# A change to a kernel

A Trainium2 kernel in Tile for eight cores. Each change is traced through the code before it is run; then its result is given, and at the end why.

## The inputs

From the reference program:

~~~python
D_MODEL = 1024
BATCH = 1
SEQ = 2048
DEPTH = 2
GRID_W = 64
CTX_LEN = 256
HEAD_DIM = 64
BLOCK_Q = 128
ROPE_THETA = 10000.0
EPS = 1e-6
NEG_INF = -1e30
A_HEADS = 8
A_KV_HEADS = 2
B_HEADS = 8
NA_ROWS = 8
NA_COLS = 16
C_HEADS = 4
D_HEADS = 8
D_KV_HEADS = 2
D_WINDOW = 128
MIX_EVEN = (A_HEADS + B_HEADS) * HEAD_DIM
MIX_ODD = C_HEADS * 2 * HEAD_DIM + D_HEADS * HEAD_DIM
EVEN_SPLITS = (A_HEADS * HEAD_DIM, A_KV_HEADS * HEAD_DIM, A_KV_HEADS * HEAD_DIM,
               B_HEADS * HEAD_DIM, B_HEADS * HEAD_DIM, B_HEADS * HEAD_DIM, MIX_EVEN)
ODD_SPLITS = (C_HEADS * 2 * HEAD_DIM, C_HEADS * 2 * HEAD_DIM, C_HEADS * 2 * HEAD_DIM,
              D_HEADS * HEAD_DIM, D_KV_HEADS * HEAD_DIM, D_KV_HEADS * HEAD_DIM, MIX_ODD)
IN_EVEN = sum(EVEN_SPLITS)
IN_ODD = sum(ODD_SPLITS)
N_EVEN = (DEPTH + 1) // 2
N_ODD = DEPTH // 2
SCALE = HEAD_DIM ** -0.5
kernel_name = 'hybrid_prefix_dit_block'
_drawn_inputs = setup_float32
def setup_float32(seed: int = 0) -> dict:
    key = jax.random.key(0)
    ks = jax.random.split(key, 17)
    f32 = jnp.float32
    def nrm(k, shape, s):
        return jax.random.normal(k, shape, f32) * s
    return {
        'x': nrm(ks[0], (BATCH, SEQ, D_MODEL), 1.0),
        'c': nrm(ks[1], (BATCH, D_MODEL), 1.0),
        'ctx': nrm(ks[2], (BATCH, CTX_LEN, D_MODEL), 1.0),
        'c_ctx': nrm(ks[3], (D_MODEL,), 1.0),
        'w_mod': nrm(ks[4], (DEPTH, D_MODEL, 3 * D_MODEL), 0.5 * D_MODEL ** -0.5),
        'b_mod': nrm(ks[5], (DEPTH, 3 * D_MODEL), 0.02),
        'w_in_even': nrm(ks[6], (N_EVEN, D_MODEL, IN_EVEN), D_MODEL ** -0.5),
        'w_out_even': nrm(ks[7], (N_EVEN, MIX_EVEN, D_MODEL), MIX_EVEN ** -0.5),
        'a_q_norm': 1.0 + nrm(ks[8], (N_EVEN, HEAD_DIM), 0.02),
        'a_k_norm': 1.0 + nrm(ks[9], (N_EVEN, HEAD_DIM), 0.02),
        'b_rpb': nrm(ks[10], (N_EVEN, B_HEADS, 2 * NA_ROWS - 1, 2 * NA_COLS - 1), 0.1),
        'w_in_odd': nrm(ks[11], (N_ODD, D_MODEL, IN_ODD), D_MODEL ** -0.5),
        'w_out_odd': nrm(ks[12], (N_ODD, MIX_ODD, D_MODEL), MIX_ODD ** -0.5),
        'c_lambda': nrm(ks[13], (N_ODD, 4, HEAD_DIM), 0.1),
        'c_subln': 1.0 + nrm(ks[14], (N_ODD, 2 * HEAD_DIM), 0.02),
        'd_sinks': nrm(ks[15], (N_ODD, D_HEADS), 0.5),
        'final_norm': 1.0 + nrm(ks[16], (D_MODEL,), 0.02),
    }
def setup_float32(seed=0):
    import zlib
    import numpy as np
    out = dict(_drawn_inputs(seed))
    spreads = {}
    factors = {'ctx': 3.459,
     'b_mod': 4.96,
     'a_q_norm': 8.0,
     'a_k_norm': 8.0,
     'b_rpb': 42.059,
     'c_lambda': 8.0,
     'c_subln': 37.469,
     'd_sinks': 64.0,
     'final_norm': 8.107}
    for name, (base, spread) in spreads.items():
        noise = np.random.default_rng([zlib.crc32(name.encode()), seed]).standard_normal(out[name].shape)
        drawn = base * np.exp(spread * noise) if base else spread * noise
        out[name] = jnp.asarray(drawn.astype(out[name].dtype))
    for name, factor in factors.items():
        out[name] = (out[name] * factor).astype(out[name].dtype)
    return out
def setup_inputs():
    return {k: jnp.asarray(v).astype(jnp.bfloat16) for k, v in setup_float32(0).items()}
~~~

## The kernel

This version passes the check below. Parts that the changes do not touch are left out, as marked.

~~~python
import numpy as np
import ml_dtypes
import concourse.bass as bass
from concourse import bass_isa, mybir
from concourse.kernels.custom_comms.mesh import tile_mesh_allgather_device, tile_mesh_alltoall_device
F32, BF = mybir.dt.float32, mybir.dt.bfloat16
AF = mybir.ActivationFunctionType
ALU = mybir.AluOpType
AX = mybir.AxisListType
RG = [list(range(8))]
NT = 288
EPS = 1e-6
# ... lines 13 to 34 left out
def _tables():
# ... lines 36 to 51 left out
    for vi, (edge, b) in enumerate(var):
        for w, (c0, n) in enumerate(GRP):
# ... lines 54 to 81 left out
def kernel(tc, ins, outs):
# ... lines 83 to 91 left out
    V, S, G, T = nc.vector, nc.scalar, nc.gpsimd, nc.tensor
    import contextlib
    with contextlib.ExitStack() as st:
        P1 = st.enter_context(tc.sbuf_pool(name="p1", bufs=1))
        PW = st.enter_context(tc.sbuf_pool(name="pw", bufs=1))
        P2 = st.enter_context(tc.sbuf_pool(name="p2", bufs=2))
        PP = st.enter_context(tc.sbuf_pool(name="pp", bufs=3))
        PS = st.enter_context(tc.psum_pool(name="ps", bufs=2))
# ... lines 100 to 110 left out
        def s_tile():
            return PS.tile([128, 1024], F32, name="s_ps", tag="s")
# ... lines 113 to 116 left out
        def jb_tile():
            return PA.tile([128, 1024], BF, name="jb_ps", tag="a")
        def body(safe):
            pin[0] = False
            def wload(src, c0, n, tag, after=None):
                t = PW.tile([128, 8, n], BF, name=tag + "_w", tag=tag)
                if after is not None:
# ... lines 124 to 129 left out
                return t
            def dup(ap):
                return bass.AP(ap.tensor, ap.offset, [[0, 1], [0, 2], [1, 64]])
            ident_ = P1.tile([128, 128], BF, name="ident")
            cstT = P1.tile([128, cst_np.shape[1] - 128], BF, name="cstT")
            small = P1.tile([22, 128], BF, name="small")
            gain = P1.tile([2, 128], BF, name="gain")
            nc.sync.dma_start(out=small[0:8, :], in_=ins["c"][0, :].rearrange("(a b) -> a b", a=8))
            nc.sync.dma_start(out=small[8:16, :], in_=ins["c_ctx"][:].rearrange("(a b) -> a b", a=8))
            nc.sync.dma_start(out=small[16:22, :], in_=ins["b_mod"][:, :].rearrange("l (j b) -> (l j) b", j=3))
            nc.sync.dma_start(out=ident_[:], in_=cst_d[:, 0:128])
            wm = [P1.tile([128, 8, 384], BF, name=f"wm{l}", tag=("r0", "r3")[l]) for l in range(2)]
            nc.sync.dma_start(out=wm[0][:], in_=ins["w_mod"][0].rearrange("(k p) n -> p k n", p=128))
            xc = PW.tile([128, 3, 1024], BF, name="xc", tag="x4")
            xin, cin = xc[:, 0:2, :], xc[0:32, 2, :]
            for t in range(2):
                nc.sync.dma_start(out=xin[:, t], in_=ins["x"][0, 128 * t:128 * t + 128, :])
            nc.sync.dma_start(out=cin, in_=ins["ctx"][0])
            rope = P1.tile([128, 2, NT], F32, name="rope")
            nc.sync.dma_start(out=rope[:], in_=rope_d[bass.ds(pid, 1)].rearrange("o p a t -> p (o a) t"))
            for i, nm in enumerate(("a_q_norm", "a_k_norm")):
                nc.sync.dma_start(out=gain[i:i + 1, :].rearrange("o (a b) -> o a b", a=2), in_=dup(ins[nm][0, :]))
            zr = P1.tile([1, 560], BF, name="zr")
            G.memset(zr[:], 0.0)
            nc.sync.dma_start(out=zr[0:1, 48:48 + 465], in_=ins["b_rpb"][0, 0].rearrange("a b -> (a b)").unsqueeze(0))
            we = ins["w_in_even"][0]
            ident = ident_[:, :]
            blk = cstT[:, 0:128]
            ones = cstT[:, 128:256]
            perm = cstT[:, 256:384]
            trilo = cstT[:, 384:512]
            triup = cstT[:, 512:640]
            eps = P1.tile([128, 1], F32, name="eps")
            G.memset(eps[:], EPS)
            scq = P1.tile([128, 1], F32, name="scq")
            G.memset(scq[0:64, :], 0.125)
            G.memset(scq[64:128, :], 1.0)
            mhalf = P1.tile([128, 8], F32, name="mhalf")
            G.memset(mhalf[:], -0.5)
            S.preload_act_table_set("natural_log_exp_and_others")
            rcs = P1.tile([128, 64], F32, name="rcs")
            G.memset(rcs[:], 1.0)
            shc = P1.tile([128, 1], F32, name="shc")
            G.memset(shc[:], -CD_SHIFT)
            smp = jb_tile()
            tr(smp[:, 0:22], small[:, :], ident[0:22, 0:22])
# ... lines 176 to 184 left out
            for l in range(2):
                m_ = P1.tile([128, 8, 6], F32, name=f"mods{l}")
                mods.append(m_)
                modv.append(m_[:].rearrange("p r (j v) -> p (r j) v", j=3))
                sc1.append(P1.tile([128, 8, 2], F32, name=f"sc1{l}"))
# ... lines 190 to 204 left out
            w_aq = wload(we, 0, 512, "x3b", modms[0][0:1, 0, 0:1])
            nc.sync.dma_start(out=rp_d[:].unsqueeze(0), in_=zr[:])
            w_bqk = wload(we, 768, 1024, "x1")
# ... lines 208 to 212 left out
            gp_ = jb_tile()
# ... lines 214 to 216 left out
            V.tensor_copy(out=gq[:, 1:2], in_=gp_[:, 1:2])
            ssx = P1.tile([128, 3], F32, name="ssx")
            G.memset(ssx[:], 1.0)
            pj = [PP.tile([128, 1024], BF, name="pj", tag="p") for _ in range(2)]
            S.activation(out=pj[0][:], in_=xin[:, 0, :], func=AF.Square, accum_out=ssx[:, 0:1])
            V.scalar_tensor_tensor(out=pj[1][:], in0=xin[:, 1, :], scalar=1.0, in1=xin[:, 1, :], op0=ALU.mult, op1=ALU.mult, accum_out=ssx[:, 1:2])
            S.activation(out=pj[0][0:32, :], in_=cin, func=AF.Square, accum_out=ssx[0:32, 2:3])
            rsx = P1.tile([128, 3], F32, name="rsx")
            S.activation(out=rsx[:], in_=ssx[:], func=AF.Ln, scale=1.0 / 1024, bias=eps[:])
            S.activation(out=rsx[:], in_=rsx[:], func=AF.Exp, scale=-0.5)
            dgx = P1.tile([128, 3, 128], BF, name="dgx")
            for t in range(2):
                V.tensor_scalar(out=dgx[:, t, :], in0=ident, scalar1=rsx[:, t:t + 1], scalar2=None, op0=ALU.mult)
            V.tensor_scalar(out=dgx[0:32, 2, 0:32], in0=ident[0:32, 0:32], scalar1=rsx[0:32, 2:3], scalar2=None, op0=ALU.mult)
            keep = tc.keep_in_program_order
            def raw(dst, k0, n):
                for k in range(k0, k0 + n):
                    o = NT * (k - k0)
                    for t in range(2):
# ... lines 236 to 243 stand in the diff
                keep(mm(cp[:, 32 * k:32 * k + 32], cin[:, 128 * k:128 * k + 128], dgx[0:32, 2, 0:32], k == 0, True))
            keep(plus1(0))
            hc0 = P2.tile([128, 8, 32], F32, name="hc0", tag="rs")
            keep(V.tensor_tensor(out=hc0[:], in0=cp[:, 0:256].rearrange("p (k q) -> p k q", k=8), in1=sc1[0][:, :, 1:2].to_broadcast([128, 8, 32]), op=ALU.mult))
            G.tensor_tensor(out=h0[:, :, 256:NT], in0=hc0[:], in1=modv[0][:, 0:8, 1:2].to_broadcast([128, 8, 32]), op=ALU.add)
            for g in range(4):
                sp = a_tile()
                for kk in range(2):
                    k = 2 * g + kk
                    for t in range(2):
                        keep(mm(sp[:, 256 * kk + 128 * t:256 * kk + 128 * t + 128], xin[:, t, 128 * k:128 * k + 128], dgx[:, t, :], kk + t == 0, True))
                for kk in range(2):
                    k = 2 * g + kk
                    if g % 2:
                        keep(S.activation(out=h0[:, k, 0:256], in_=sp[:, 256 * kk:256 * kk + 256], func=AF.Identity, scale=sc1[0][:, k, 0:1], bias=modv[0][:, k, 0:1]))
# ... lines 259 to 268 stand in the diff
                    if k % 2:
                        S.activation(out=h[:, k, 0:256], in_=u[:, k, 0:256], func=AF.Identity, scale=sc1[l][:, k, 0:1], bias=modv[l][:, k, 0:1])
                    else:
                        V.tensor_scalar(out=h[:, k, 0:256], in0=u[:, k, 0:256], scalar1=sc1[l][:, k, 0:1], scalar2=modv[l][:, k, 0:1], op0=ALU.mult, op1=ALU.add)
                hc = P2.tile([128, 8, 32], F32, name="hc", tag="rs")
                V.tensor_tensor(out=hc[:], in0=u[:, :, 256:NT], in1=sc1[l][:, :, 1:2].to_broadcast([128, 8, 32]), op=ALU.mult)
                V.tensor_tensor(out=h[:, :, 256:NT], in0=hc[:], in1=modv[l][:, 0:8, 1:2].to_broadcast([128, 8, 32]), op=ALU.add)
                return h
            def sqk(src, k):
                sq = P2.tile([128, NT], BF, name="sq", tag="sq")
                if k % 2:
                    S.activation(out=sq[:], in_=src[:, k, :], func=AF.Square)
                else:
                    V.tensor_tensor(out=sq[:], in0=src[:, k, :], in1=src[:, k, :], op=ALU.mult)
                return sq
            def proj(lhs, rhs, n, dst, first=True):
                for k in range(8):
                    mm(dst, lhs(k), rhs(k), first and k == 0, k == 7)
            def proj2(w, ca, cb, h, n, dst):
                for k in range(8):
                    mm(dst[0:64, 0:n], w[:, k, ca:ca + 64], h[:, k, 0:n], k == 0, k == 7)
                    mm(dst[64:128, 0:n], w[:, k, cb:cb + 64], h[:, k, 0:n], k == 0, k == 7)
            def normrope(pss, g, e=G):
                R = range(len(pss))
                qg = [P2.tile([128, NT], BF, name="qg", tag="qn") for _ in R]
                sq = [P2.tile([128, NT], BF, name="sqn", tag="sq") for _ in R]
                for i in R:
                    S.activation(out=sq[i][:], in_=pss[i], func=AF.Square)
                    S.activation(out=qg[i][:], in_=pss[i], func=AF.Copy, scale=gq[:, g:g + 1])
                ss, rt = [a_tile() for _ in R], [a_tile() for _ in R]
# ... lines 299 to 301 left out
                rs = [P2.tile([128, NT], F32, name="rsn", tag="rs") for _ in R]
                t1 = [P2.tile([128, NT], F32, name="t1", tag="t1") for _ in R]
                t2 = [P2.tile([128, NT], F32, name="t2", tag="t2") for _ in R]
                for i in R:
                    S.activation(out=rs[i][:], in_=ss[i][:, 0:NT], func=AF.Ln, scale=1.0 / 64, bias=eps[:])
                    e.tensor_tensor(out=t1[i][:], in0=qg[i][:], in1=rope[:, 0, :], op=ALU.mult)
                    V.tensor_tensor(out=t2[i][:], in0=rt[i][:, 0:NT], in1=rope[:, 1, :], op=ALU.mult)
                for i in R:
                    S.activation(out=rs[i][:], in_=rs[i][:], func=AF.Exp, scale=-0.5)
                for i in R:
                    V.tensor_tensor(out=t2[i][:], in0=t1[i][:], in1=t2[i][:], op=ALU.add)
                return list(zip(t2, rs))
            aA = P1.tile([128, UA], BF, name="aA", tag="aA")
            G.memset(aA[:, 0:576], 0.0)
            G.memset(aA[64:65, 0:288], 1.0)
            G.memset(aA[0:1, 288:576], 1.0)
            G.memset(aA[:, 576:UA], 1.0)
            qr = P1.tile([128, 4, NT], BF, name="qr", tag="qr")
            qaug = P1.tile([128, 8, NT], BF, name="qaug", tag="qaug")
            G.memset(qaug[:], 0.0)
            ps = s_tile()
            proj(lambda k: w_akv[:, k, 0:128], lambda k: h0[:, k, :], NT, ps[:, 0:NT])
            pv_ = s_tile()
            proj(lambda k: h0[:, k, 0:128], lambda k: w_akv[:, k, 128:256], 128, pv_[:, 0:128])
# ... lines 326 to 331 stand in the diff
            S.copy(out=aA[:, 576:836].rearrange("p (s e) -> p s e", s=4)[:, :, 0:64], in_=pv_[:, 0:256].rearrange("p (s d) -> p s d", s=4))
            S.copy(out=aA[:, 836:868], in_=pv_[:, 512:544])
            V.tensor_tensor(out=aA[0:64, 0:288], in0=t1[0:64, :], in1=t2[0:64, :], op=ALU.mult)
            V.tensor_tensor(out=aA[64:128, 288:576], in0=t1[64:128, :], in1=t2[64:128, :], op=ALU.mult)
            rA = P1.tile([128, 8, UA], BF, name="rA", tag="r0")
            w_bv = wload(we, 1792, 512, "x3a", aA[0:1, 0:1])
            V.tensor_copy(out=wm[1][0:1, 0, 0:1], in_=aA[0:1, 0:1])
            nc.sync.dma_start(out=wm[1][:], in_=ins["w_mod"][1].rearrange("(k p) n -> p k n", p=128))
            maskb = P1.tile([128, 7, 256], BF, name="maskb", tag="bia")
            V.tensor_copy(out=maskb[0:1, 0, 0:1], in_=aA[0:1, 0:1])
            nc.sync.dma_start(out=maskb[:], in_=mb_d[:, :].rearrange("p (v q) -> p v q", v=7))
            w_z0 = wload(we, 2304, 1024, "x2", aA[0:1, 0:1])
            rpl = P1.tile([128, 465], BF, name="rpl", tag="yT")
            V.tensor_copy(out=rpl[0:1, 0:1], in_=aA[0:1, 0:1])
            nc.sync.dma_start(out=rpl[:], in_=ins["b_rpb"][0, 0].rearrange("a b -> (a b)").partition_broadcast(128))
            shb = P1.tile([128, 1], F32, name="shb")
            tile_mesh_allgather_device(tc, rA[:], aA[:], "R p f -> S p R f", replica_groups=RG)
            order = tc.manual_schedule(engines={mybir.EngineType.PE})
            order.__enter__()
            qps = []
            for j2 in range(2):
                ps = s_tile()
                for j in range(2):
                    proj2(w_aq, 64 * (2 * j2 + j), 256 + 64 * (2 * j2 + j), h0, NT, ps[:, 512 * j:512 * j + 512])
                qps.append(ps)
            def qpair(j2):
                tt = normrope([qps[j2][:, 512 * jj:512 * jj + NT] for jj in range(2)], 0)
                for jj in range(2):
                    V.tensor_tensor(out=qr[:, 2 * j2 + jj, :], in0=tt[jj][0][:], in1=tt[jj][1][:], op=ALU.mult)
                c = 2 * j2
                G.tensor_copy(out=qaug[0:64, c:c + 2, :], in_=qr[0:64, c:c + 2, :])
# ... lines 363 to 369 stand in the diff
                        queue.pop(0)[1]()
                def fold(qt, o, i):
                    queue.append((qt, lambda: V.tensor_tensor(out=o, in0=o, in1=i, op=ALU.max)))
                def chunk(hh, qt, ch, mx, wd):
                    n = 512 if ch < 4 else 256
                    pss = [a_tile(), a_tile()]
                    for s in range(2):
                        r = slice(64 * s, 64 * s + 64)
                        if ch < 4:
                            kk = rA[r, 2 * ch:2 * ch + 2, 288 * s:288 * s + 256]
                        else:
                            kk = rA[r, :, 288 * s + 256:288 * s + 288]
                        mm(pss[s][:, 0:n], qr[r, hh, 128 * qt:128 * qt + 128], kk, True, True)
                    for s in range(2):
                        if wd is None:
                            V.reduce_max(out=mx[:, s, ch:ch + 1], in_=pss[s][:, 0:n], axis=AX.X)
                        else:
                            S.copy(out=wd[:, ch, s, :], in_=pss[s][:, 0:n])
                def rows(hh):
                    rp = a_tile()
                    for qt in range(2):
                        mm(rp[64:65, 128 * qt:128 * qt + 128], mxn[:, 0, hh, qt:qt + 1], ident, qt == 0, True)
# ... lines 392 to 401 stand in the diff
                            if wd is not None and ch == 0:
# ... lines 403 to 409 stand in the diff
                                w = wd[:, 0]
                                fold(qt, w, wd[:, 2])
# ... lines 412 to 430 stand in the diff
                    yield from g
            def both(*gens):
                gens = list(gens)
                while gens:
                    for g in list(gens):
                        try:
                            yield next(g)
                        except StopIteration:
                            gens.remove(g)
            def weave(main, side, ratio):
                due = 0.0
                for _ in main:
                    due += ratio
                    while due >= 1.0:
                        due -= 1.0
                        next(side, None)
            def drain(g):
                for _ in g:
                    pass
# ... lines 450 to 454 left out
            rB = PW.tile([128, 8, UB], BF, name="rB", tag="x4")
            qs = None
            def bproj():
# ... lines 458 to 460 left out
                for h in range(0, 8, 2):
                    ps = s_tile()
                    for u in range(2):
                        proj2(w_bqk, 64 * (h + u), 512 + 64 * (h + u), h0, NT, ps[:, 512 * u:512 * u + 512])
                        yield
                    S.activation(out=tB[:, h:h + 2, :], in_=ps[:].rearrange("p (u e) -> p u e", u=2)[:, :, 0:NT], func=AF.Copy, scale=scq[:])
            def bproj2():
                V.tensor_copy(out=aB[0:64, :, 0:NT], in_=tB[0:64, :, :])
                for w in range(3):
                    V.tensor_copy(out=aB[64:128, :, 128 * w:128 * w + 128].rearrange("p h (r c) -> p h r c", r=4),
                                  in_=tB[64:128, :, 0:256].rearrange("p h (r c) -> p h r c", r=4)[:, :, :, WIN[w]:WIN[w] + 32])
                V.tensor_copy(out=aB[64:128, :, 384:416], in_=tB[64:128, :, 256:288])
                for w in range(3):
                    ps = s_tile()
                    proj(lambda k: h0w[:, k, w, :], lambda k: w_bv[:, k, :], 512, ps[:, 0:512])
                    S.copy(out=aB[:, :, 416 + 65 * w:416 + 65 * w + 64], in_=ps[:, 0:512].rearrange("p (h d) -> p h d", h=8))
                    yield
                vcp = s_tile()
                for h in range(8):
                    for k in range(8):
                        mm(vcp[0:64, 32 * h:32 * h + 32], w_bv[:, k, 64 * h:64 * h + 64], h0[:, k, 256:288], h == 0 and k == 0, k == 7)
                S.copy(out=aB[0:64, :, 611:643], in_=vcp[0:64, 0:256].rearrange("p (h q) -> p h q", h=8))
                tile_mesh_alltoall_device(tc, rB[:], aB[:], "R p S f -> S p R f", replica_groups=RG)
                modulate(1)
                nonlocal qs
                qs = P1.tile([128, 8, 416], BF, name="qs", tag="r3")
                nc.sync.dma_start(out=qs[0:64, :, :], in_=rB[64:128, :, 0:416])
                nc.sync.dma_start(out=qs[64:128, :, 0:NT], in_=rB[0:64, :, 0:NT])
                yield
            def zgate(wz, h, n, z, mk=s_tile, w=512, order=(0, 2, 4, 6)):
                for m in order:
                    ps = mk()
                    for u in range(2):
                        proj(lambda k: wz[:, k, 128 * (m + u):128 * (m + u) + 128], lambda k: h[:, k, 0:n], n, ps[:, w * u:w * u + n], w == 512 or u == 0)
                        yield
                    pv = ps[:, 0:2 * w].rearrange("p (u e) -> p u e", u=2)[:, :, 0:n]
                    th = P2.tile([128, 2, NT], BF, name="th", tag="th")
# ... lines 498 to 503 left out
            sB = P1.tile([128, 8, NT], BF, name="sB", tag="s0")
            yB = P1.tile([128, 8, NT], BF, name="yB", tag="r4")
            def onorm(acc, n, on, dup, col=None):
                rc = P2.tile([128, 6], F32, name="rc", tag="rc") if col is None else rcs[:, col:col + n]
# ... lines 508 to 513 left out
            def bprep():
# ... lines 515 to 518 left out
                for g in range(2):
                    vct = P2.tile([64, 4, 32], BF, name="vct", tag="vct")
                    G.tensor_copy(out=vct[:], in_=rB[0:64, 4 * g:4 * g + 4, 611:643])
                    tps.append(vct)
                yield
                for g in range(2):
                    tp = jb_tile()
                    tr(tp[:, 0:64], tps[g][:].rearrange("p a b -> p (a b)"), ident[0:64, 0:64])
                    V.tensor_copy(out=vcB[:, g, 0:64], in_=tp[:, 0:64])
                yield
# ... lines 529 to 532 left out
            class BStep:
                def __init__(self, p, j):
                    self.p, self.j = p, j
                    self.blocks = []
                    for u in range(2):
# ... lines 538 to 540 left out
                        lst = [("k", b, v0 + z) for z, b in enumerate(kb)] + [("x", 0, 0), ("x", 1, 0)]
                        self.blocks.append(lst[2 * j:2 * j + 2])
                    self.last = j == 2
                def psum(self):
# ... lines 545 to 551 left out
                    for z in range(2):
                        for w, (c0, m) in enumerate(GRP):
# ... lines 554 to 570 left out
                fold = (2, 2, 256)
                def scores(self):
                    sp = self.psum()
                    n = [256 * len(b) for b in self.blocks]
                    self.pt = pt = PP.tile([128, 1024], BF, name="pb", tag="p")
# ... lines 576 to 595 left out
                def normalise(self):
                    self.on = PW.tile([128, 6, 2, 64], BF, name="onB", tag=("x3a", "x3b")[self.p % 2])
                    onorm(bacc[self.p][:, 0:390].rearrange("p (w e) -> p w e", w=6), 6, self.on[:], True, 6 * self.p)
                def gate(self):
                    tp = jb_tile()
                    for w in range(6):
                        tr(tp[:, 128 * w:128 * w + 128], self.on[:, w].rearrange("p a d -> p (a d)"), ident)
                    for w, (c0, n) in enumerate(GRP):
# ... lines 604 to 607 left out
            class BCtxStep:
# ... lines 609 to 616 left out
                fold = (1, 4, 256)
# ... lines 618 to 627 left out
                def normalise(self):
                    self.on = P2.tile([128, 2, 2, 64], BF, name="onc", tag="on")
                    onorm(self.acc[:, 0:130].rearrange("p (w e) -> p w e", w=2), 2, self.on[:], True, 24)
                def gate(self):
                    tp = jb_tile()
# ... lines 633 to 641 left out
            def aprep():
                vcts = []
                for g in range(2):
                    vct = P2.tile([128, 4, 32], BF, name="vctA", tag="vctA")
                    V.tensor_copy(out=vct[:], in_=rA[:, 4 * g:4 * g + 4, 836:868])
                    vcts.append(vct)
                for s in range(2):
                    V.tensor_copy(out=kxA[:, s], in_=rA[:, :, 288 * s + 256:288 * s + 288])
                V.tensor_copy(out=qcx[:], in_=qr[:, :, 256:288])
                yield
                for g in range(2):
                    tp = jb_tile()
                    tr(tp[:, 0:128], vcts[g][:].rearrange("p a b -> p (a b)"), ident)
                    V.tensor_copy(out=vcA[:, g, :, 0:64], in_=tp[:, 0:128].rearrange("p (s d) -> p s d", s=2))
                yield
# ... lines 657 to 666 left out
            class AStep:
# ... lines 668 to 684 left out
                def normalise(self):
                    acc4 = aacc[self.s, self.h0][:, 0:260].rearrange("p (i e) -> p i e", i=4)
                    on = self.on = P2.tile([128, 2, 2, 64], BF, name="onA", tag="on")
                    rc = P2.tile([128, 6], F32, name="rc", tag="rc")
# ... lines 689 to 691 left out
                def gate(self):
                    tp = jb_tile()
                    for qt in range(2):
                        tr(tp[:, 128 * qt:128 * qt + 128], self.on[:, qt].rearrange("p h d -> p (h d)"), ident)
                    m = (4 * self.s + self.h0) // 2
                    V.scalar_tensor_tensor(out=yT[:, m, 0:256], in0=tp[:, 0:256], scalar=0.5, in1=zT[:, m, 0:256], op0=ALU.mult, op1=ALU.mult)
            def acmax():
                mcx = P1.tile([128, 2], BF, name="mcx")
                for s in range(2):
                    r = slice(64 * s, 64 * s + 64)
                    pss = a_tile()
                    mm(pss[:, 0:256], qcx[r].rearrange("p a b -> p (a b)"), rA[r, :, 288 * s + 256:288 * s + 288], True, True)
                    V.tensor_reduce(out=mcx[:, s:s + 1], in_=pss[:, 0:256], axis=AX.X, op=ALU.max, negate=True)
                yield
                rp = a_tile()
                mm(rp[64:65, 0:128], mcx[:, 0:1], ident, True, True)
                mm(rp[0:1, 0:128], mcx[:, 1:2], ident, True, True)
                V.tensor_copy(out=qaug[64:65, 0:4, 256:288], in_=rp[64:65, 0:128].rearrange("p (h q) -> p h q", h=4))
                V.tensor_copy(out=qaug[0:1, 4:8, 256:288], in_=rp[0:1, 0:128].rearrange("p (h q) -> p h q", h=4))
                yield
            class ACtxStep:
# ... lines 713 to 725 left out
                def normalise(self):
                    self.on = P2.tile([128, 2, 2, 64], BF, name="ona", tag="on")
                    onorm(self.acc[:, 0:130].rearrange("p (w e) -> p w e", w=2), 2, self.on[:], True)
                def gate(self):
                    tp = jb_tile()
# ... lines 731 to 737 left out
            def pipeline(steps, due, side=(), rate=0.0, lag=2):
                N, i, c = len(steps), 0, 0.0
                while i < N + lag or any(j >= i for j in due):
                    if i < N:
                        steps[i].scores()
                    for f in due.pop(i, []):
                        f()
                    c += rate
                    while c >= 1.0:
                        c -= 1.0
                        next(side, None)
                    if lag <= i < N + lag:
                        st_ = steps[i - lag]
                        if st_.values():
                            st_.normalise()
                            due.setdefault(i + 3, []).append(st_.gate)
# ... lines 754 to 756 left out
            def exact(groups, tags):
                for steps in groups:
                    w = PW.tile([128, 2, 1024], F32, name="wide", tag=tags[0])
                    mx_ = PW.tile([128, 1024], F32, name="rowmax", tag=tags[1])
                    sc, red = w[:, 0, :], w[:, 1, :]
                    for st_ in steps:
                        st_.stage(st_.psum(), sc)
                        G.partition_all_reduce(red, sc, 128, bass_isa.ReduceOp.max)
                        if st_ is steps[0]:
# ... lines 766 to 768 left out
                    if steps[0].fold:
                        a, k, q = steps[0].fold
# ... lines 771 to 776 left out
                    else:
# ... lines 778 to 781 left out
                        V.tensor_tensor(out=sv, in0=sk, in1=mv, op=ALU.subtract)
                        steps[-1].sink = P2.tile([1, 1024], BF, name="sink", tag="rs")
                        S.activation(out=steps[-1].sink[:], in_=red[0:1, :], func=AF.Exp)
                    for st_ in steps:
                        st_.stage(st_.psum(), sc)
                        V.tensor_tensor(out=sc, in0=sc, in1=mx_[:], op=ALU.subtract)
                        st_.pt = PP.tile([128, 1024], BF, name="pts", tag="p")
                        S.activation(out=st_.pt[:], in_=sc, func=AF.Exp)
                        if st_.values():
                            st_.normalise()
                            st_.gate()
            bp = bproj()
            qpair(0)
            next(bp), next(bp)
            qpair(1)
            for vi, b in enumerate((0, 1, 2, 1, 2, 0, 1)):
                for w, (c0, n) in enumerate(GRP):
                    o = biasb[:, vi, GOFF[w]:GOFF[w] + 4 * n].rearrange("p (r c) -> p r c", r=4)
                    base = rT[:]
                    xs, ts_ = 4 * b + 3, 31 - (c0 - WIN[w])
# ... lines 802 to 810 stand in the diff
            as2 = [AStep(s, 2, k2) for s in range(2) for k2 in range(9)]
            mix, steps = [], as1 + as2
            later = []
            if safe:
                later, bs = [bs[3 * p:3 * p + 3] for p in range(5)], []
            for i, st_ in enumerate(steps):
                mix.append(st_)
                if i % 3 and bs:
                    mix.append(bs.pop(0))
            pipeline(mix + [ACtxStep()], {}, side, 0.8)
            tc.keep_in_program_order(plus1(1))
            tc.keep_in_program_order(S.preload_act_table_set("natural_log_exp_and_others"))
            exact(later, ("x1", "x2"))
            order.__exit__(None, None, None)
            dgs = P1.tile([128, 8, 128], BF, name="dgs", tag="r0")
            for m in range(8):
                G.tensor_scalar(out=dgs[:, m, :], in0=ident, scalar1=modv[1][:, 16 + m, 0:1], scalar2=None, op0=ALU.mult)
            w_o0 = wload(ins["w_out_even"][0], 0, 1024, "x1")
            wo = ins["w_in_odd"][0]
            w_dkv = wload(wo, 2048, 256, "wc", qs[0:1, 0, 0:1])
            w_ckv = wload(wo, 512, 1024, "x2")
            w_dq = wload(wo, 1536, 512, "x3a", yB[0:1, 0, 0:1])
            w_cq = wload(wo, 0, 512, "x3b", yB[0:1, 0, 0:1])
# ... lines 834 to 837 left out
            x1T = xT
            ssn = a_tile()
            for m2 in range(4):
                for u in range(2):
# ... lines 842 to 844 left out
                    for v, (a, b) in enumerate(((0, 256), (256, NT))):
                        V.scalar_tensor_tensor(out=x1T[:, m, a:b], in0=ps[:, a:b], scalar=modv[0][:, 16 + m, v:v + 1], in1=xT[:, m, a:b], op0=ALU.mult, op1=ALU.add)
                    sq = sqk(x1T, m)
                    mm(ssn[:, 0:NT], ones, sq[:], m == 0, m == 7)
            rs1 = P2.tile([128, NT], F32, name="rs1", tag="rs")
            S.activation(out=rs1[:], in_=ssn[:, 0:NT], func=AF.Ln, scale=1.0 / 1024, bias=eps[:])
            rsb1 = P2.tile([128, NT], BF, name="rsb1", tag="rsb")
            S.activation(out=rsb1[:], in_=rs1[:], func=AF.Exp, scale=-0.5)
            gb = P1.tile([128, 1024], BF, name="gb", tag="bia")
            for m4 in range(2):
                gp = a_tile()
                mm(gp[:, 0:512], ones, dgs[:, 4 * m4:4 * m4 + 4, :], True, True)
                S.copy(out=gb[:, 512 * m4:512 * m4 + 512], in_=gp[:])
# ... lines 858 to 861 left out
            w_o1 = wload(ins["w_out_odd"][0], 0, 1024, "x1")
            def rope1(ps, n, scl, dst):
                qn = P2.tile([128, NT], BF, name="qn", tag="qn")
# ... lines 865 to 867 left out
                t1 = P2.tile([128, NT], BF, name="t1b", tag="t1")
                V.tensor_tensor(out=t1[:, 0:n], in0=qn[:, 0:n], in1=ropeb[:, 0, 0:n], op=ALU.mult)
                t2 = P2.tile([128, NT], BF, name="t2b", tag="t2")
# ... lines 871 to 876 left out
            aCt = P1.tile([128, 4, UC], BF, name="aCt", tag="tabs")
# ... lines 878 to 886 left out
            for t in range(2):
# ... lines 888 to 890 left out
                pvs.append(ps[:, o:o + 512])
            proj(lambda k: w_dkv[:, k, 0:128], lambda k: h1[:, k, :], NT, ps[:, 512:512 + NT])
            proj(lambda k: w_dkv[:, k, 128:256], lambda k: h1[:, k, 256:288], 32, ps[:, 992:1024], False)
            S.copy(out=aD[:, 288:548].rearrange("p (s e) -> p s e", s=4)[:, :, 0:64], in_=pv_[:, 0:256].rearrange("p (s d) -> p s d", s=4))
            rope1(ps[:, 512:512 + NT], NT, 1.0, aD[:, 0:288])
            S.copy(out=aD[:, 548:580], in_=ps[:, 992:1024])
            tile_mesh_allgather_device(tc, rD[:], aD[:], "R p f -> S p R f", replica_groups=RG)
            for t in range(2):
                S.copy(out=aCt[:, :, 288 + 129 * t:288 + 129 * t + 128], in_=pvs[t].rearrange("p (h d) -> p h d", h=4))
            for h in range(4):
# ... lines 901 to 904 left out
                S.copy(out=aC[h][:, 546:578], in_=ps[:, 512:544])
                tile_mesh_allgather_device(tc, rC[h][:], aC[h], "R p f -> S p R f", replica_groups=RG)
            late = tc.keep_in_program_order
# ... lines 908 to 912 left out
            late(V.tensor_scalar(out=sublc[:], in0=sbl[:], scalar1=0.5 * (1.0 - LAM0), scalar2=None, op0=ALU.mult))
# ... lines 914 to 916 left out
            late(V.tensor_tensor(out=lp[:], in0=lv[:, 0::2, :], in1=lv[:, 1::2, :], op=ALU.mult))
            ls = P1.tile([128, 2], F32, name="ls")
            late(V.reduce_sum(out=ls[:], in_=lp[:], axis=AX.X))
            late(S.activation(out=ls[:], in_=ls[:], func=AF.Exp))
            lam = P1.tile([128, 1], F32, name="lam")
            late(V.scalar_tensor_tensor(out=lam[:], in0=ls[:, 0:1], scalar=LAM0, in1=ls[:, 1:2], op0=ALU.add, op1=ALU.subtract))
# ... lines 923 to 925 left out
            late(V.tensor_scalar(out=skm[:], in0=skb[:], scalar1=CD_SHIFT, scalar2=60.0, op0=ALU.subtract, op1=ALU.min))
            ske = P1.tile([128, 8], F32, name="ske")
            late(S.activation(out=ske[:], in_=skm[:], func=AF.Exp))
            skf = P1.tile([128, 8], F32, name="skf")
            late(V.tensor_scalar(out=skf[:], in0=skb[:], scalar1=60.0 + CD_SHIFT, scalar2=60.0 + CD_SHIFT, op0=ALU.max, op1=ALU.subtract))
            late(S.activation(out=skf[:], in_=skf[:], func=AF.Exp, scale=-1.0))
# ... lines 932 to 934 left out
            late(V.tensor_scalar(out=mke[:, 0, :], in0=trilo, scalar1=edg[:, 0:1], scalar2=None, op0=ALU.mult))
            late(V.tensor_scalar(out=mke[:, 1, :], in0=triup, scalar1=edg[:, 1:2], scalar2=None, op0=ALU.mult))
            x1n = P1.tile([128, 2, 1024], BF, name="x1n", tag="s0")
            for t in range(2):
                for k4 in range(2):
                    tp = jb_tile()
# ... lines 941 to 955 left out
            zg = zgate(w_z1, h1, 256, zT1, a_tile, 256, (4, 6, 0, 2))
# ... lines 957 to 969 left out
            for g in range(2):
                tp = jb_tile()
                vct = P2.tile([128, 4, 32], BF, name="vctD", tag="vctA")
# ... lines 973 to 978 left out
            kxC = PW.tile([128, 4, 256], BF, name="kxC", tag="wc")
            fo = P1.tile([128, 2, 1026], BF, name="fo", tag="qaug")
            G.memset(fo[:, 1, 1024:1026], 0.0)
            fr = [PW.tile([128, 8, 1024 + 2 * t], BF, name=f"fr{t}", tag=("x2", "x4")[t]) for t in range(2)]
            ov = out[0].rearrange("(r t p) d -> t p r d", r=8, t=2)
            def cprep(h):
                V.tensor_copy(out=kxC[:, h, :].rearrange("p (a b) -> p a b", a=8), in_=rC[h][:, :, 256:288])
                for g in range(2):
                    tp = jb_tile()
                    vct = P2.tile([128, 4, 32], BF, name="vctC", tag="vctA")
# ... lines 989 to 991 left out
            class DStep:
# ... lines 993 to 1006 left out
                def stage(self, sp, sc):
                    V.tensor_copy(out=sc[:], in_=sp[:])
                    if self.z in (0, 2):
                        mk = P2.tile([128, 128], F32, name="mkn", tag="dg")
# ... lines 1011 to 1013 left out
                fold = None
# ... lines 1015 to 1033 left out
                def normalise(self):
                    on = self.on = P2.tile([128, 8, 64], BF, name="onD", tag="on")
                    for s in range(2):
# ... lines 1037 to 1043 left out
                        else:
# ... lines 1045 to 1047 left out
                            rf_ = P2.tile([128, 4], F32, name="rcd", tag="rcd")
# ... lines 1049 to 1051 left out
                def gate(self):
                    b = self.b
                    tp = jb_tile()
# ... lines 1055 to 1057 left out
            class CStep:
                def __init__(self, qt, h, k0):
                    self.qt, self.h, self.k0, self.nk = qt, h, k0, min(4, 18 - k0)
                def psum(self):
                    h, qt = self.h, self.qt
                    sp = s_tile()
                    for kk in range(self.nk):
                        kt = self.k0 + kk
                        for m in range(2):
                            r = slice(64 * m, 64 * m + 64)
                            kv_ = rC[h][r, kt // 2, 128 * (kt % 2):128 * (kt % 2) + 128] if kt < 16 else kxC[r, h, 128 * (kt - 16):128 * (kt - 16) + 128]
                            mm(sp[:, 512 * m + 128 * kk:512 * m + 128 * kk + 128], kv_, qc[r, h, 128 * qt:128 * qt + 128], kk == 0, True)
# ... lines 1070 to 1076 left out
                fold = (2, 4, 128)
# ... lines 1078 to 1082 left out
                def values(self):
                    h = self.h
                    if self.k0 == 0:
                        cacc[self.qt, h] = c_tile()
                    acc = cacc[self.qt, h]
# ... lines 1088 to 1093 left out
                def normalise(self):
                    acc = cacc[self.qt, self.h]
                    rr = P2.tile([128, 1], F32, name="rr", tag="rr")
                    c = 42 + 8 * self.qt + 2 * self.h
                    V.reciprocal(out=rcs[:, c:c + 2], in_=acc[:, 0:258].rearrange("p (m e) -> p m e", m=2)[:, :, 128])
                    V.tensor_scalar(out=rr[:], in0=rcs[:, c + 1:c + 2], scalar1=lam[:], scalar2=None, op0=ALU.mult)
                    yc = P2.tile([128, 128], F32, name="yc", tag="yc")
                    o1 = P2.tile([128, 128], F32, name="o1", tag="o1")
                    ssq = P2.tile([128, 1], F32, name="ssq", tag="ssq")
# ... lines 1103 to 1107 left out
                    yn = self.yn = P2.tile([128, 128], BF, name="yn", tag="yn")
                    V.tensor_scalar(out=yn[:], in0=yc[:], scalar1=ssq[:], scalar2=None, op0=ALU.mult)
                def gate(self):
                    h, qt = self.h, self.qt
                    tp = jb_tile()
                    tr(tp[:, 0:128], self.yn[:], ident)
                    V.scalar_tensor_tensor(out=yT1[:, h, 128 * qt:128 * qt + 128], in0=tp[:, 0:128], scalar=sublc[:], in1=zT1[:, h, 128 * qt:128 * qt + 128], op0=ALU.mult, op1=ALU.mult)
            def finish(t):
                x2 = PW.tile([128, 1024], F32, name="x2", tag=("x3a", "x3b")[t])
                sq2 = P2.tile([128, 2], F32, name="sq2", tag="sq2")
                junk = P2.tile([128, 512], BF, name="junk", tag="rs")
                if t == 1 and not safe:
                    ok = P2.tile([128, 2], F32, name="ok", tag="ok")
# ... lines 1121 to 1127 left out
                for k in (4, 5, 6, 7, 0, 1, 2, 3):
                    for n in range(2):
                        mm(ps[n][:, 0:512], yT1[:, k, 128 * t:128 * t + 128], wog[:, k, 512 * n:512 * n + 512], k == 4, k == 3)
                    if k in (5, 7, 1):
                        yield
                    if k == 2:
                        yield
# ... lines 1135 to 1137 left out
                r2 = P2.tile([128, 1], F32, name="r2", tag="r2")
# ... lines 1139 to 1144 left out
                yield
            dacc, cacc = {}, {}
            steps = [DStep(b, z) for b in range(2) for z in range(5)]
            steps += [CStep(qt, h, k0) for qt in range(2) for h in range(4) for k0 in range(0, 18, 4)]
            due = {11 + 5 * h: [lambda h=h: cprep(h)] for h in range(4)}
            fin = [finish(t) for t in range(2)]
            def then(i, due, t):
                for j in range(4):
                    due.setdefault(i + 1 + j, []).append(lambda: next(fin[t], None))
                due.setdefault(i + 5, []).append(lambda: next(fin[t], None))
            for st_ in steps:
                if isinstance(st_, CStep) and st_.h == 3 and st_.k0 == 16:
                    st_.then = lambda i, due, t=st_.qt: then(i, due, t)
            if safe:
                drain(zg)
                for f in sorted(due):
                    due[f][0]()
                exact([steps[0:5], steps[5:10]], ("x3a", "x3b"))
                for t in range(2):
                    exact([steps[10 + 20 * t + 5 * h:15 + 20 * t + 5 * h] for h in range(4)], ("x3a", "x3b"))
                    drain(fin[t])
            else:
                pin[0] = True
                pipeline(steps, due, zg, 1.0)
# ... lines 1169 to 1173 left out
            fl = P2.tile([128, 1], BF, name="fl", tag="fl")
# ... lines 1175 to 1177 left out
            fi = P2.tile([1, 1], mybir.dt.int32, name="fi", tag="fi")
# ... lines 1179 to 1183 left out
~~~

## The check

Each version is built for the chip and then run in the instruction-level simulator with its race detector on. The run must end, and the outputs must be finite and agree with the reference within bounds. A version can fail by a data race, a semaphore race, a deadlock, NaN or inf, wrong values, a read of memory that it has not written, or a refusal by the build. The simulator fills memory that was never written with NaN and refuses most reads of bytes that still belong to an earlier tile. Tile gives a tile its slot at its first write; tiles of one tag take their slots in the order in which the code first writes them, while other ready work may be reordered; a deadlock over slots is found when the kernel is built.

## Change 1, to the kernel above

~~~diff
--- before.py
+++ after.py
@@ -236,8 +236,8 @@
                         keep(T.transpose(dst[:, o + 128 * t:o + 128 * t + 128], xin[:, t, 128 * k:128 * k + 128], ident))
                     keep(T.transpose(dst[:, o + 256:o + 288], cin[:, 128 * k:128 * k + 128], ident[0:32, 0:32]))
             xT = P1.tile([128, 8, NT], BF, name="xT")
-            rp = PS.tile([128, 2048], BF, name="raw_ps", tag="s")
-            raw(rp, 0, 3)
+            rps = [jb_tile()]
+            raw(rps[0], 0, 3)
             h0 = P1.tile([128, 8, NT], BF, name="h0", tag="h")
             cp = s_tile()
             for k in range(8):
@@ -259,10 +259,8 @@
                     else:
                         keep(V.tensor_scalar(out=h0[:, k, 0:256], in0=sp[:, 256 * kk:256 * kk + 256], scalar1=sc1[0][:, k, 0:1], scalar2=modv[0][:, k, 0:1], op0=ALU.mult, op1=ALU.add))
             def rawcopy(i):
-                keep((S.copy if i else V.tensor_copy)(out=xT[:, 3 * i:3 * i + 3, :], in_=rp[:, 1024 * i:1024 * i + 864].rearrange("p (k q) -> p k q", k=3)))
+                keep((S.copy if i else V.tensor_copy)(out=xT[:, 3 * i:3 * i + 3, :], in_=rps[i][:, 0:864].rearrange("p (k q) -> p k q", k=3)))
             rawcopy(0)
-            raw(rp[:, 1024:2048], 3, 3)
-            rawcopy(1)
             def hmod(u, l):
                 h = P1.tile([128, 8, NT], BF, name=f"h{l}", tag="h")
                 for k in range(8):
@@ -326,6 +324,9 @@
             ((t1, t2),) = normrope([ps[:, 0:NT]], 1, V)
             proj(lambda k: h0[:, k, 128:256], lambda k: w_akv[:, k, 128:256], 128, pv_[:, 128:256], False)
             proj(lambda k: w_akv[:, k, 128:256], lambda k: h0[:, k, 256:288], 32, pv_[:, 512:544])
+            rps.append(jb_tile())
+            raw(rps[1], 3, 3)
+            rawcopy(1)
             tp = jb_tile()
             raw(tp, 6, 2)
             keep(V.tensor_copy(out=xT[:, 6:8, :], in_=tp[:, 0:576].rearrange("p (k q) -> p k q", k=2)))
@@ -363,7 +364,6 @@
                 G.tensor_copy(out=qaug[64:128, 4 + c:6 + c, :], in_=qr[64:128, c:c + 2, :])
             mxn = P1.tile([128, 2, 4, 2], BF, name="mxn")
             def smax(heads, folded=()):
-                late = wide = None
                 queue = []
                 def pop(n):
                     for _ in range(min(n, len(queue))):
@@ -392,10 +392,8 @@
                         mm(rp[0:1, 128 * qt:128 * qt + 128], mxn[:, 1, hh, qt:qt + 1], ident, qt == 0, True)
                     V.tensor_copy(out=qaug[64:65, hh, 0:256], in_=rp[64:65, 0:256])
                     V.tensor_copy(out=qaug[0:1, 4 + hh, 0:256], in_=rp[0:1, 0:256])
-                for hh in heads:
-                    mxs = [P2.tile([128, 2, 5], F32, name=f"mx{t}", tag=f"mx{t}") for t in range(2)]
-                    if hh in folded and wide is None:
-                        wide = PW.tile([128, 2, 4, 2, 512], BF, name="wide", tag="x1")
+                def walk(hh, buf):
+                    mxs = [P2.tile([128, 2, 5], F32, name=f"mx{t}", tag=f"mx{t}{buf}") for t in range(2)]
                     for qt in range(2):
                         for ch in range(5):
                             wd = wide[:, qt] if hh in folded and ch < 4 else None
@@ -403,7 +401,6 @@
                                 while any(t == qt for t, _ in queue):
                                     pop(1)
                             chunk(hh, qt, ch, mxs[qt], wd)
-                            pop(2)
                             if wd is not None and ch in (1, 3):
                                 fold(qt, wd[:, ch - 1], wd[:, ch])
                             if wd is not None and ch == 3:
@@ -412,19 +409,25 @@
                                 for e in (256, 128):
                                     fold(qt, w[:, :, 0:e], w[:, :, e:2 * e])
                                 queue.append((qt, lambda w=w, m=mxs[qt]: V.tensor_reduce(out=m[:, :, 3], in_=w[:, :, 0:128], axis=AX.X, op=ALU.max)))
-                            yield
-                            if ch == 3 and late is not None:
-                                while any(t == 3 for t, _ in queue):
-                                    pop(1)
-                                rows(late)
-                                late = None
+                            yield ch
                         def fin(mv=mxs[qt][:, :, 3:5] if hh in folded else mxs[qt][:], o=mxn[:, :, hh, qt]):
                             V.tensor_reduce(out=o, in_=mv, axis=AX.X, op=ALU.max, negate=True)
                         queue.append((3, fin))
-                    late = hh
+                wide = PW.tile([128, 2, 4, 2, 512], BF, name="wide", tag="x1")
+                late = []
+                for pair in heads:
+                    for ch in both(*[walk(hh, i) for i, hh in enumerate(pair)]):
+                        pop(1)
+                        yield
+                        if ch == 3 and late:
+                            while any(t == 3 for t, _ in queue):
+                                pop(1)
+                            rows(late.pop(0))
+                    late += pair
                 pop(len(queue))
                 yield
-                rows(late)
+                for hh in late:
+                    rows(hh)
                 yield
             def chain(*gens):
                 for g in gens:
@@ -802,9 +805,11 @@
                     src = bass.AP(base.tensor, base.offset + xs * 32 + ts_, [list(base.ap[0]), [-32, 4], [-1, n]])
                     tc.keep_in_program_order(G.tensor_tensor(out=o, in0=src, in1=o, op=ALU.add))
             next(bp), next(bp)
-            side = chain(aprep(), smax((0, 1, 2, 3), (1, 2)), acmax())
+            side = chain(aprep(), smax(((1, 0), (2, 3)), (1, 2)), acmax())
             zg, pb = zgate(w_z0, h0, NT, zT), bprep()
-            weave(chain(bp, bproj2(), (next(zg) for _ in range(5)), pb, zg), side, 1.7)
+            weave(bp, side, 3.2)
+            weave(bproj2(), side, 3.0)
+            weave(chain((next(zg) for _ in range(5)), pb, zg), side, 1.7)
             V.tensor_reduce(out=shb[:], in_=rpl[:], axis=AX.X, op=ALU.max, negate=True)
             bs = [BStep(p, j) for p in range(4) for j in range(3)] + [BCtxStep()]
             as1 = [AStep(s, 0, k2) for s in range(2) for k2 in range(9)]
~~~

### Trace

1. The hunks, in the diff's order.
   - Hunk 1: raw transposes 0 to 2 move from a [128, 2048] bf16 tile of tag "s" to `jb_tile()`, tag "a", [128, 1024] bf16, one 2 KiB bank.
   - Hunk 2: `rawcopy` reads `rps[i][:, 0:864]`; the second raw group leaves this place.
   - Hunk 3: the second group goes after the `pv_` projections, in another `jb_tile()`.
   - Hunks 4 to 6: `smax` walks two heads alternately through `walk(hh, buf)`, with tags `mx{t}{buf}`. One queue entry is popped per step; `wide` (tag "x1") is created before the pairs, and `late` becomes a list.
   - Hunk 7: the pairs are (1, 0) and (2, 3), with heads 1 and 2 folded. Three weaves replace one, at rates 3.2, 3.0 and 1.7.

2. Raw split. `raw(rps[0], 0, 3)` writes columns o = 0, 288, 576, each 288 wide, so 0 to 863 are written. `rawcopy(0)` reads exactly 0:864, viewed as 3 x 288, and the 1728 bytes fit a bank. `raw(rps[1], 3, 3)` uses `NT * (k - k0)`, again 0 to 863, and `rps.append` precedes it, so `rps[1]` exists at `rawcopy(1)`. `xT[:, 3:6]` is written there and `xT[:, 6:8]` by the following `tp`. The source `xin` lies in `xc`, tag "x4", whose next printed tile is `rB`, written after this. The tile is read by ScalarE from PSUM as bf16 into SBUF, which the Trainium skill's PSUM page allows at element alignment. This part closes.

3. Maxima and names. `walk` receives each head as its own argument, so `hh`, `mxs` and the default arguments of `fin` belong to one generator. An unfolded head fills mx columns 0 to 4 by `reduce_max`. A folded head fills column 4 by `reduce_max` and column 3 by the queued `tensor_reduce`, and `fin` reads 3:5. `wide` is assigned before the first `walk` is advanced, so the closure finds it. Columns are written before they are read.

4. Queue. One folded query tile adds a fold at ch 1, then at ch 3 a fold, the fold with `wd[:, 2]`, two halvings and a reduce: six, plus `fin`. The companion adds one `fin`. The pair gives ten pops per query tile against eight entries. Before `wide[:, qt]` is rewritten at ch 0 by head 2, `while any(t == qt for t, _ in queue)` empties that query tile's entries. At ch 3 with `late` filled, entries marked 3 are popped before `rows(late.pop(0))`, so head 1's and head 0's `mxn` precede their use. This closes.

5. When is `wide` first written, and who owns tag "x1" then? `w_bqk = wload(we, 768, 1024, "x1")` is [128, 8, 1024] bf16, 16 KiB per partition, in `PW` with `bufs=1`. `wide` is 2 * 4 * 2 * 512 * 2 = 16384 bytes in the same single slot. Its slot becomes free only after the last read of `w_bqk`, which is in `bproj`: `proj2(w_bqk, 64 * (h + u), 512 + 64 * (h + u), ...)`.

6. `bproj` by hand. The printed loop yields for (h, u) = (0,0), (0,1), (2,0), (2,1), (4,0), (4,1), (6,0), (6,1). Two `next(bp)` follow `qpair(0)` and two more precede `side = chain(...)`. Four are used, so `weave(bp, side, 3.2)` starts with (4,0).

7. The weave by hand.
   - After (4,0), due is 3.2, so three side steps run. The printed `aprep` yields twice; the third step leaves it and enters `smax`. Its first walk is head 1: `chunk(1, 0, 0, ...)`, folded, with `S.copy(out=wd[:, ch, s, :], ...)`. This is the first write of `wide`.
   - After (4,1), due is 3.4: head 0 ch 0, head 1 ch 1, head 0 ch 1.
   - After (6,0), due is 3.6: head 1 ch 2, head 0 ch 2, head 1 ch 3.
   - Only then comes (6,1), the last read of `w_bqk`.

   Lines 657 to 666 may belong to `aprep`, but further yields there would have to number seven or more to push the first `wide` write past (6,1); the printed body shows two.

8. Was this so before the change? Head 0, unfolded, came first and took ten steps. At rate 1.7 the four remaining `bp` yields gave 1, 2, 2 and 1 side steps, six in all: two for `aprep` and four for head 0. `wide` was first written by head 1, after `bproj` had issued its last read. The old order therefore closed the question that the new order opens.

9. Can the copies be deferred until (6,1) has run? TensorE is under `tc.manual_schedule(engines={mybir.EngineType.PE})`, entered before this and left after the later pipeline, so its matmuls keep code order: head 1 ch 0, (4,1), head 0 ch 0, head 1 ch 1, head 0 ch 1, (6,0), head 1 ch 2, head 0 ch 2, head 1 ch 3, (6,1). Each head 1 chunk takes two `a_tile()` results of 512 fp32 columns, one bank each. Each is freed only by its copy into `wide`.

10. Banks. The Trainium skill's PSUM page gives eight banks of 2 KiB per partition. `PS` has two slots of tag "s", each 1024 fp32, which are four banks, so at most four remain for tag "a". Head 1 ch 0 holds two and head 1 ch 1 holds two more. Head 0 ch 1 then finds none, and (6,0) and (6,1) stand behind it on TensorE. Even without knowing the hidden pool's depth, reaching (6,1) would need eight undrained head 1 banks for ch 0 to 3 plus the two-bank `ps`: ten, over eight.

11. The cycle: the copies to `wide` wait for the "x1" slot; that waits for the (6,1) matmuls; those wait in TensorE order for "a" tiles; those wait for the copies. ScalarE or VectorE reordering breaks no edge of it.

12. The weaves at 3.0 and 1.7 come later and change nothing in this. The finding is an ordering cycle over slots, met while the schedule is built, on every schedule that keeps TensorE's order. No other printed place shows a fault. The forecast is a deadlock at build time, with the unseen lines of `aprep` and `a_tile` as the remaining doubt.

Verdict before the run: it deadlocks (chance of passing: 6 in 100).

### Result

The version deadlocked.

~~~text
concourse.bass_interp.DeadlockException: Deadlock detected!
Tile fo_2831 (needed by I-2832, InstMemset from kernel.py::986) is waiting for a slot of tag 'qaug' of pool 'p1' (bufs=1); all of that tag's slots are held by qaug_294.
Tile wide_673 (needed by I-680, InstTensorCopy from kernel.py::387) is waiting for a slot of tag 'x1' of pool 'pw' (bufs=1); all of that tag's slots are held by x1_w_207.
Tile x2_w_2194 (needed by I-2195, InstDMACopy from kernel.py::129) is waiting for a slot of tag 'x2' of pool 'pw' (bufs=1); all of that tag's slots are held by x2_w_378.
Tile a_ps_713 (needed by I-715, InstMatmult from kernel.py::106) is waiting for a slot of tag 'a' of pool 'pa' (bufs=4); all of that tag's slots are held by a_ps_676, a_ps_677, a_ps_706, a_ps_707.
If the tiles on a line above must be live at the same time, raise bufs= for their tag or give some of them another tag.
Core 0, ins I-712, InstTensorTensor from kernel.py::372 deadlocked waiting for instruction I-711, InstTensorCopy from kernel.py::387 to complete in instruction I-712
Core 0, ins I-712, InstTensorTensor from kernel.py::372 deadlocked waiting for instruction I-680, InstTensorCopy from kernel.py::387 to complete in instruction I-712
Core 0, ins I-716, InstMatmult from kernel.py::106 deadlocked waiting for instruction I-715, InstMatmult from kernel.py::106 to start in instruction I-716
Core 0, ins I-717, InstTensorReduce from kernel.py::385 deadlocked waiting for instruction I-715, InstMatmult from kernel.py::106 to complete in instruction I-717
Core 0, ins I-718, InstTensorReduce from kernel.py::385 deadlocked waiting for instruction I-716, InstMatmult from kernel.py::106 to complete in instruction I-718
Core 0, ins I-721, InstMatmult from kernel.py::106 deadlocked waiting for instruction I-716, InstMatmult from kernel.py::106 to start in instruction I-721
Core 0, ins I-722, InstMatmult from kernel.py::106 deadlocked waiting for instruction I-72
~~~

## Trying a fix

Steps 5 to 11 found it: `wide_673` waits for tag 'x1', held by `x1_w_207`; copy I-680 therefore waits, and `a_ps_713` for I-715 waits behind four 'a' tiles. The repair must start `smax` only after (6,1), without losing side steps.

~~~diff
--- before.py
+++ after.py
@@ -808,5 +808,6 @@
             side = chain(aprep(), smax(((1, 0), (2, 3)), (1, 2)), acmax())
             zg, pb = zgate(w_z0, h0, NT, zT), bprep()
-            weave(bp, side, 3.2)
+            weave((next(bp) for _ in range(3)), side, 0.7)
+            weave(bp, side, 10.0)
             weave(bproj2(), side, 3.0)
             weave(chain((next(zg) for _ in range(5)), pb, zg), side, 1.7)
~~~

The first three yields give 0, 1 and 1 side steps, which are the two of `aprep`; the ten after (6,1) enter `smax`, so `wide` follows every read of `w_bqk`. The total stays at twelve, so the later rates still write the maxima rows of heads 0 and 1 before `AStep` reads them. Remaining risks are a fault that the deadlock hid, such as slots around `modulate(1)`, or the space for the added `mx` tags. Chance of passing: 85 in 100.

The patched version passed the check.

The run confirms that no `smax` step is needed before (6,1); it was not on a chip. The patch cures the fault and keeps twelve side steps, giving up the overlap of `smax` with `bproj`'s last projections. "must start `smax` only after (6,1)" is too strong: only the writes of `wide` must run after it, and the head 1 chunks that stand before (6,1) in the code must leave TensorE enough "a" slots to reach it; or `wide` needs another slot. No other printed place shows the slip.

## Why change 1 failed

The rule that decides the case is Tile's: a tag's slot passes on only after the last reader of the tile that holds it. If the tag has one slot and that reader stands in an engine's fixed order behind work that needs the new tile's first write, the wait closes on itself.

Before the change, unfolded head 0 at rate 1.7 kept every write of `wide` behind the last `w_bqk` read.

On a chip. The build stops while the instructions are being ordered, so no program exists and nothing reaches a chip.

The trace in hindsight. The forecast was right. Steps 7, 9 and 10 decided it, and they hold. Step 1 miscounts the diff's hunks: there are eight, `smax` spans hunks 4 to 7, and the pairs and weaves are in hunk 8; nothing rests on the numbering.

The message settles two doubts: "a" has four slots, and `aprep` has no unseen yields enough to move the first `wide` write past the last `w_bqk` read. Steps 7 and 10 leaned on left-out lines and said so. Step 9's code order under `manual_schedule` was inferred from the name and is borne out by I-721 waiting for I-716 to start.

The patched version spends the same twelve side steps, two before (6,1) and ten after it, and passes, which agrees with the counts of steps 6 and 7.

To carry over. When a change reorders or speeds up a woven generator whose first write takes a one-slot tag, count the side steps up to the old tile's last reader, and check whether that reader sits behind the waiting work on an engine kept in code order, with too few free slots for the work in front of it to go through.
